# A change to a kernel

A Trainium2 kernel in Tile for eight cores. Each change is traced through the code before it is run; then its result is given, and at the end why.

## The inputs

From the reference program:

~~~python
D_MODEL = 1024
BATCH = 1
SEQ = 512
DEPTH = 2
HEAD_DIM = 64
NA_HEADS = 8
DIFF_HEADS = 4
GQA_Q_HEADS = 8
GQA_KV_HEADS = 2
BRANCH_WIDTH = 512
N_BRANCHES = 3
D_FF = 2816
GRID_W = 64
NA_WIN_ROWS = 8
NA_WIN_COLS = 16
WINDOW = 128
BLOCK = 128
T5_BUCKETS = 32
T5_MAX_DIST = 128
T5_HEADS = DIFF_HEADS + GQA_Q_HEADS
NEG_INF = -1e30
EPS = 1e-6
PROJ_SPLITS = (
    NA_HEADS * HEAD_DIM, NA_HEADS * HEAD_DIM, NA_HEADS * HEAD_DIM,
    DIFF_HEADS * 2 * HEAD_DIM, DIFF_HEADS * 2 * HEAD_DIM, DIFF_HEADS * 2 * HEAD_DIM,
    GQA_Q_HEADS * HEAD_DIM, GQA_KV_HEADS * HEAD_DIM, GQA_KV_HEADS * HEAD_DIM,
)
W_IN_COLS = sum(PROJ_SPLITS)
PROJ_OFFSETS = tuple(sum(PROJ_SPLITS[:i + 1]) for i in range(len(PROJ_SPLITS) - 1))
kernel_name = "hybrid_parallel_gated_encoder"
_drawn_inputs = setup_float32
def setup_float32(seed: int = 0) -> dict:
    key = jax.random.key(0)
    ks = jax.random.split(key, 16)
    def nrm(k, shape, scale):
        return jax.random.normal(k, shape, jnp.float32) * scale
    return {
        "x": nrm(ks[0], (BATCH, SEQ, D_MODEL), 1.0),
        "w_in": nrm(ks[1], (DEPTH, D_MODEL, W_IN_COLS), D_MODEL ** -0.5),
        "w_branch": nrm(ks[2], (DEPTH, N_BRANCHES, BRANCH_WIDTH, D_MODEL), BRANCH_WIDTH ** -0.5),
        "w_gate": nrm(ks[3], (DEPTH, D_MODEL, N_BRANCHES * D_MODEL), D_MODEL ** -0.5),
        "b_gate": nrm(ks[4], (DEPTH, N_BRANCHES * D_MODEL), 0.02),
        "w_o": nrm(ks[5], (DEPTH, D_MODEL, D_MODEL), D_MODEL ** -0.5),
        "norm_g": 1.0 + nrm(ks[6], (DEPTH, 3, D_MODEL), 0.02),
        "final_g": 1.0 + nrm(ks[7], (D_MODEL,), 0.02),
        "ffn_w_gate": nrm(ks[8], (DEPTH, 2, D_MODEL, D_FF), D_MODEL ** -0.5),
        "ffn_w_up": nrm(ks[9], (DEPTH, 2, D_MODEL, D_FF), D_MODEL ** -0.5),
        "ffn_w_down": nrm(ks[10], (DEPTH, 2, D_FF, D_MODEL), D_FF ** -0.5),
        "na_rpb": nrm(ks[11], (DEPTH, NA_HEADS, 2 * NA_WIN_ROWS - 1, 2 * NA_WIN_COLS - 1), 0.1),
        "diff_lambda": nrm(ks[12], (DEPTH, 4, HEAD_DIM), 0.1),
        "diff_subln_g": 1.0 + nrm(ks[13], (DEPTH, 2 * HEAD_DIM), 0.02),
        "gqa_sink": nrm(ks[14], (DEPTH, GQA_Q_HEADS), 0.5),
        "rel_bias_table": nrm(ks[15], (T5_BUCKETS, T5_HEADS), 0.1),
    }
def setup_float32(seed=0):
    import zlib
    import numpy as np
    out = dict(_drawn_inputs(seed))
    spreads = {}
    factors = {'b_gate': 8.0,
     'final_g': 2.855,
     'na_rpb': 6.242,
     'diff_lambda': 2.699,
     'diff_subln_g': 4.578,
     'gqa_sink': 8.0}
    for name, (base, spread) in spreads.items():
        noise = np.random.default_rng([zlib.crc32(name.encode()), seed]).standard_normal(out[name].shape)
        drawn = base * np.exp(spread * noise) if base else spread * noise
        out[name] = __import__('jax').numpy.asarray(drawn.astype(out[name].dtype))
    for name, factor in factors.items():
        out[name] = (out[name] * factor).astype(out[name].dtype)
    return out
def setup_inputs():
    return {k: jnp.asarray(v).astype(jnp.bfloat16) for k, v in setup_float32(0).items()}
~~~

## The kernel

This version passes the check below. Parts that the changes do not touch are left out, as marked.

~~~python
import math
import ml_dtypes
import numpy as np
from concourse import bass, mybir
BF = mybir.dt.bfloat16
F32 = mybir.dt.float32
ALU = mybir.AluOpType
ACT = mybir.ActivationFunctionType
GROUPS = [list(range(8))]
EPS = 1e-6
HT = 256
NEG = -1e30
# ... lines 13 to 32 left out
def _consts():
# ... lines 34 to 43 left out
    par = np.zeros((8, 2), np.float32)
    par[0::2, 0] = 1.0
    par[1::2, 1] = 1.0
    return np.eye(128).astype(bf), onehot, namask, par
def kernel(tc, ins, outs):
    nc = tc.nc
    v, sc, gp, te, sy = nc.vector, nc.scalar, nc.gpsimd, nc.tensor, nc.sync
# ... lines 51 to 65 left out
    ):
        def psum(dtype=F32, n=512):
            return pp.tile([128, n], dtype, tag="ps", name="ps")
        def bc_cols(ap, n):
            return ap.unsqueeze(1).broadcast_to([ap.shape[0], n, ap.shape[1]])
        xa = [sp.tile([128, 2, 1024], BF, tag=f"got{s}", bufs=1, name="xa") for s in range(2)]
# ... lines 72 to 76 left out
        ident = kp.tile([128, 128], BF, name="ident")
        sc.dma_start(out=ident[:], in_=d_ident[:, :])
        grow = kp.tile([8, 128], BF, name="grow")
        sc.dma_start(out=grow[:], in_=ins["norm_g"][0, 0].rearrange("(k p) -> k p", p=128))
        onehot = kp.tile([33, 1024], BF, name="onehot")
        sc.dma_start(out=onehot[:], in_=d_onehot[:, :])
        namask = kp.tile([128, 64], BF, name="namask")
        sc.dma_start(out=namask[:], in_=d_namask[:, :])
# ... lines 85 to 96 left out
        def load_ffn(l, i):
# ... lines 98 to 101 left out
            for c0, ws in ((0, gs), (352, us)):
                for q in range(0, 8, 2):
                    wdma(w[:, q : q + 2, c0 : c0 + 352], ws[:, q : q + 2, :])
# ... lines 105 to 121 left out
        par = kp.tile([128, 2], F32, name="par")
        sy.dma_start(out=par[:], in_=d_par[bass.ds(pid, 1), :].broadcast_to([128, 2]))
# ... lines 124 to 144 left out
        win, wgt, wac, wbb, wo = {}, {}, {}, {}, {}
        def load_attn(l, part):
            if part == 0:
                win[l] = wp.tile([128, 8, 768], BF, tag="win", name=f"win{l}")
            w, src = win[l], ins["w_in"][l]
            def col(c0, off, n):
                for k in range(0, 8, 512 // n):
                    wdma(
                        w[:, k : k + 512 // n, c0 : c0 + n],
# ... lines 154 to 195 left out
        ps = psum()
        for _ in range(8):
            te.matmul(ps[:], lhsT=ones[:], rhs=wake[:], start=True, stop=True)
        inv = kp.tile([8, 1], BF, name="inv")
        v.memset(inv[:], 1.0 / 1024)
        mhalf = kp.tile([128, 2], F32, name="mhalf")
        v.memset(mhalf[:], -0.5)
        scrap = kp.tile([128, 1], F32, name="scrap")
        def warm_table(func):
            sc.activation(scrap[:], mhalf[:, 0:1], func)
        warm_table(ACT.Silu)
        identf = kp.tile([128, 128], F32, name="identf")
        xres = [kp.tile([128, HT], F32, name=f"xres{s}") for s in range(2)]
        g32 = kp.tile([128, 7], F32, name="g32")
# ... lines 210 to 216 stand in the diff
            te.transpose(ps[:, 0:7], graw[:], ident[0:7, 0:7])
            v.tensor_copy(g32[:], ps[:, 0:7])
            v.tensor_scalar(hg32[:], g32[:], 0.5, None, ALU.mult)
            pt = psum(BF, 1024)
            for b in range(4):
                te.transpose(pt[:, b * 128 : (b + 1) * 128], xin[:, b, :], ident[:])
            for s in range(2):
                sc.copy(xres[s][:], pt[:, s * HT : (s + 1) * HT])
                next_xg(s, 1)
        def next_xg(s, gi):
            t = sp.tile([128, HT], F32, tag=f"xgo{s}", bufs=1, name="xgo")
            v.tensor_scalar(t[:], xres[s][:], g32[:, gi : gi + 1], None, ALU.mult)
            xgo[s] = t
        gk = kp.tile([128, 8], F32, name="gk")
        def first_g():
            ps = psum(BF, 1024)
            te.transpose(ps[:, 0:8], grow[:], ident[0:8, 0:8])
            v.tensor_copy(gk[:], ps[:, 0:8])
        def first(s):
            o = Half()
            def turn_x():
                o.bank = [psum(BF, 1024) for _ in range(2)]
                for k in range(8):
                    for b in range(2):
                        c0 = (k % 4) * HT + b * 128
                        te.transpose(
                            o.bank[k // 4][:, c0 : c0 + 128], xa[s][:, b, k * 128 : (k + 1) * 128], ident[:]
                        )
            def scale_x():
                o.xg = sp.tile([128, 8, HT], BF, tag=f"xg{s}", bufs=1, name="xg")
                for k in range(8):
                    src = o.bank[k // 4][:, (k % 4) * HT : (k % 4 + 1) * HT]
                    if k in (0, 1, 2, 4, 6):
                        v.tensor_scalar(o.xg[:, k, :], src, gk[:, k : k + 1], None, ALU.mult)
                    else:
                        sc.activation(o.xg[:, k, :], src, ACT.Copy, scale=gk[:, k : k + 1])
            def norm_x():
                ss = sp.tile([128, 2], F32, tag=f"rct{s}", bufs=1, name="ss")
                for b in range(2):
                    junk = sp.tile([128, 1024], BF, tag=f"yac{s}", bufs=1, name="junk")
                    sc.activation(junk[:], xa[s][:, b, :], ACT.Square, scale=1.0 / 32, accum_out=ss[:, b : b + 1])
                t = sp.tile([128, 2], F32, tag=f"rcu{s}", bufs=1, name="rcu")
# ... lines 259 to 265 stand in the diff
            with tc.collective(
                replica_groups=GROUPS, shared_outs=[d for d, *_ in items], sems=len(items), stream=stream
            ) as cc:
                incs = []
                for sem, (d, s_, mode, pat) in zip(cc.sems, items):
                    incs.append(cc.remote_dma_broadcast_einops(d, s_, remote_sem=sem, **{mode: pat}))
                for sem, inc, (d, *_) in zip(cc.sems, incs, items):
                    cc.wait_inc(sem, inc, acquire=[d])
        def send_x(s, gi, o, src):
            msg = sp.tile([128, HT], BF, tag=f"msg{s}", bufs=1, name="msg")
            v.scalar_tensor_tensor(msg[:], src, hg32[:, gi : gi + 1], xgo[s][:], ALU.mult, ALU.add)
            o.xg = sp.tile([128, 8, HT], BF, tag=f"xg{s}", bufs=1, name="xg")
            bcasts(f"x{s}", [(o.xg[:], msg[:], "repeat", "R p f -> S p R f")])
        def add_term(s, gi, o, src):
            v.scalar_tensor_tensor(xres[s][:], src, 0.5, xres[s][:], ALU.mult, ALU.add)
            o.sq = sp.tile([128, HT], BF, tag=f"sq{s}", bufs=1, name="sq")
            sc.activation(o.sq[:], xres[s][:], ACT.Square)
            o.later = lambda: next_xg(s, gi + 1)
        def send_q(s, o):
            ps = psum()
            te.matmul(ps[:, 0:HT], lhsT=ones[:], rhs=o.sq[:], start=True, stop=True)
            row = sp.tile([1, HT], BF, tag=f"row{s}", bufs=1, name="row")
            sc.copy(row[:], ps[0:1, 0:HT])
            o.sg = sp.tile([8, HT], BF, tag=f"sg{s}", bufs=1, name="sg")
            bcasts(f"q{s}", [(o.sg[:], row[:], "repeat", "R p f -> S (R p) f")])
        def rcol(s, o):
# ... lines 292 to 294 left out
            ps = psum()
            for b in range(2):
                te.matmul(
# ... lines 298 to 300 left out
            v.tensor_scalar(t[:], ps[:, 0:2], EPS, None, ALU.add)
# ... lines 302 to 304 left out
        def rdiag(s, rc):
            dg = sp.tile([128, HT], BF, tag=f"rdg{s}", bufs=1, name="rdg")
            for b in range(2):
                v.tensor_scalar(dg[:, b * 128 : (b + 1) * 128], ident[:], rc[:, b : b + 1], None, ALU.mult)
            return dg
        def rbc(s, dg):
            ps = psum()
            te.matmul(ps[:, 0:HT], lhsT=ones[:], rhs=dg[:], start=True, stop=True)
            r = sp.tile([128, HT], F32, tag=f"r{s}", name="r")
            sc.copy(r[:], ps[:, 0:HT])
            return r
        MS = (128, 128, 96)
        def reduce_mm(got):
            ps = psum()
            for r_ in range(8):
                te.matmul(ps[:, 0:HT], lhsT=ident[:], rhs=got[:, r_, :], start=r_ == 0, stop=r_ == 7)
            return ps
        def ffn_half(s, l, i, inp, pend, first_=False, last=False, during_down=None):
            w, d = wgu[l, i], wd[l, i]
            banks, gus, sis, acts = {}, {}, {}, {}
            def up(j, e):
                if e == 0:
                    banks[j] = psum()
                for k in range(8):
                    te.matmul(
# ... lines 330 to 335 left out
            def up_rest():
                banks[2] = psum()
                for k in range(8):
                    for b in range(2):
                        te.matmul(
# ... lines 341 to 347 left out
            def act_rest(rc):
                si = sp.tile([128, 2, 96], BF, tag=f"sr{s}", bufs=1, name="sr")
                t = sp.tile([128, 2, 96], BF, tag=f"tr{s}", bufs=1, name="tr")
                for b in range(2):
                    c0 = b * 192
                    sc.activation(si[:, b, :], banks[2][:, c0 : c0 + 96], ACT.Silu, scale=rc[:, b : b + 1])
                    v.scalar_tensor_tensor(
                        t[:, b, :], banks[2][:, c0 + 96 : c0 + 192], rc[:, b : b + 1], si[:, b, :], ALU.mult, ALU.mult
                    )
                return t
            def turn_rest(t):
                pt = psum(BF, 1024)
                for b in range(2):
                    te.transpose(pt[0:96, b * 128 : (b + 1) * 128], t[:, b, :], ident[:])
                a = sp.tile([128, HT], BF, tag=f"act{s}2", bufs=1, name="act")
                sc.copy(a[0:96], pt[0:96, 0:HT])
                acts[2] = a
            def gu(j):
                t = sp.tile([128, 2, HT], BF, tag=f"gu{s}", bufs=2, name="gu")
                v.tensor_tensor(t[:], banks[j][:].rearrange("p (e t) -> p e t", e=2), bc_cols(r[:], 2), ALU.mult)
                si = sp.tile([128, HT], BF, tag=f"si{s}", bufs=2, name="si")
                sc.activation(si[:], t[:, 0, :], ACT.Silu)
                gus[j], sis[j] = t, si
            def fin(j):
                a = sp.tile([128, HT], BF, tag=f"act{s}{j}", bufs=1, name="act")
                v.tensor_tensor(a[:], sis[j][:], gus[j][:, 1, :], ALU.mult)
                acts[j] = a
            if first_:
                up(0, 0)
                up(0, 1)
                up_rest()
                rc = rcol(s, inp)
            else:
# ... lines 381 to 413 stand in the diff
                        c0 = (2 * q + e) * 128
                        for j in js:
                            te.matmul(
                                db[q][:, e * HT : (e + 1) * HT],
                                lhsT=d[0 : MS[j], j, c0 : c0 + 128],
                                rhs=acts[j][0 : MS[j], :],
                                start=j == 2 and e == 0,
# ... lines 421 to 433 stand in the diff
                if q == 3:
                    v.tensor_copy(dst[:, 0:HT], db[q][:, 0:HT])
                    sc.copy(dst[:, HT:512], db[q][:, HT:512])
                elif q == 1:
                    v.tensor_copy(dst, db[q][:])
                else:
# ... lines 440 to 445 stand in the diff
            for b in range(2):
                db = [psum(), psum()]
                for j in (2, 0, 1):
                    for m in range(8):
                        te.matmul(
                            db[m // 4][:, (m % 4) * 128 : (m % 4 + 1) * 128],
                            lhsT=d[0 : MS[j], j, m * 128 : m * 128 + 128],
                            rhs=acts[j][0 : MS[j], b * 128 : (b + 1) * 128],
# ... lines 454 to 458 left out
                sc.copy(part[:, 0:4, :].rearrange("p e t -> p (e t)"), db[0][:])
                v.tensor_copy(part[:, 4:8, :].rearrange("p e t -> p (e t)"), db[1][:])
                got = sp.tile([128, 8, 128], BF, tag=f"md{b}", bufs=1, name="gotb")
                bcasts(f"a{b}", [(got[:], part[:], "rearrange", "R p S f -> S p R f")])
                gots.append(got)
            return gots
        def own_turned():
            t = sp.tile([128, 4, 128], F32, tag="sx", bufs=4, name="xt")
            ps = psum()
            for b in range(4):
                te.transpose(
# ... lines 470 to 473 left out
        def final_tail(xt, blocks, got, ch):
            o, n = Half(), len(blocks)
            def red():
                o.ps = psum()
                for b in range(n):
                    for r_ in range(8):
                        te.matmul(
                            o.ps[:, b * 128 : (b + 1) * 128],
                            lhsT=got[:, r_, b * 128 : (b + 1) * 128],
                            rhs=ident[:],
                            start=r_ == 0,
                            stop=r_ == 7,
                        )
            def upd():
                y = sp.tile([128, n, 128], F32, tag="gr", bufs=3, name="y")
                for b, t in enumerate(blocks):
                    v.scalar_tensor_tensor(
                        y[:, b, :], o.ps[:, b * 128 : (b + 1) * 128], 0.5, xt[:, t, :], ALU.mult, ALU.add
                    )
                o.msg_ = sp.tile([128, n * 65], F32, tag=f"ymsg{ch}", bufs=1, name="ymsg")
                v.tensor_tensor(
                    o.msg_[:, 0 : n * 64].bitcast(BF).rearrange("p (b f) -> p b f", b=n), y[:], bc_cols(gfr[:], n), ALU.mult
                )
                ss = o.msg_[:, n * 64 :]
                for b in range(n):
                    junk = sp.tile([128, 128], BF, tag="dsq", name="junk")
                    sc.activation(junk[:], y[:, b, :], ACT.Square, scale=1.0 / 32, accum_out=ss[:, b : b + 1])
                o.out = sp.tile([128, 8, n * 65], F32, tag=f"xg{ch}", bufs=1, name="out")
                bcasts(f"x{ch}", [(o.out[:], o.msg_[:], "repeat", "R p f -> S p R f")])
            def store():
                t = sp.tile([128, n], F32, tag=f"rcu{ch}", bufs=1, name="rf")
                ss = o.out[:, :, n * 64 :]
                v.tensor_reduce(t[:], ss.rearrange("p r b -> p b r"), mybir.AxisListType.X, ALU.add)
                t2 = sp.tile([128, n], F32, tag=f"rcv{ch}", bufs=1, name="rf2")
                gp.tensor_scalar(t2[:], t[:], EPS, None, ALU.add)
                rc = sp.tile([128, n], F32, tag=f"rc{ch}", name="rf3")
                gp.tensor_tensor(rc[:], t2[:], mhalf[:, 0:n], ALU.pow)
                for b, tb in enumerate(blocks):
                    res = sp.tile([128, 8, 128], BF, tag=f"yac{tb % 2}", bufs=1, name="res")
                    src = o.out[:, :, b * 64 : (b + 1) * 64].bitcast(BF)
                    v.tensor_scalar(res[:, 0:6, :], src[:, 0:6, :], rc[:, b : b + 1], None, ALU.mult)
                    sc.activation(res[:, 6:8, :], src[:, 6:8, :], ACT.Copy, scale=rc[:, b : b + 1])
# ... lines 516 to 522 stand in the diff
            o = Half()
# ... lines 524 to 538 stand in the diff
                add_term(s, gi, o, o.ps[:, 0:HT])
            def ssq():
                send_q(s, o)
            o.pre, o.red, o.msg, o.upd, o.ssq = pre, red, msg, upd, ssq
            return o
        nab, bdt, bgt, neglam, subs, hb, nsink, ebs, nraw = {}, None, None, {}, {}, {}, {}, {}, {}
        t5w = None
        def t5_vectors():
            for which, scr in ((0, scr_d), (1, scr_g)):
                vec = sp.tile([128, 1024], BF, tag=f"md{which}", bufs=1, name="vec")
                tb = tabs[:, which : which + 1].broadcast_to([33, 128])
                for hf in range(2):
                    ps = psum()
                    te.matmul(ps[:], lhsT=tb, rhs=onehot[:, hf * 512 : (hf + 1) * 512], start=True, stop=True)
                    sc.activation(vec[:, hf * 512 : (hf + 1) * 512], ps[:], ACT.Copy, scale=8.0)
                sy.dma_start(out=scr[0 : 128 * 1024].rearrange("(p j) -> p j", j=1024), in_=vec[:])
        def t5_load():
            nonlocal t5w, bgt
            t5w = sp.tile([128, 896], BF, tag="vt", bufs=1, name="bdw")
# ... lines 558 to 564 left out
        def t5_end():
            nonlocal bdt
            bdt = kp.tile([128, 768], BF, name="bdt")
            v.tensor_scalar(bdt[:], t5w[:, 128:896], par[:, 0:1], None, ALU.mult)
            v.scalar_tensor_tensor(bdt[:], t5w[:, 0:768], par[:, 1:2], bdt[:], ALU.mult, ALU.add)
# ... lines 570 to 574 left out
        def na_load(l):
            raw = sp.tile([128, 528], BF, tag="yb0" if l == 0 else "nraw1", bufs=1, name="nraw")
# ... lines 577 to 583 left out
        def na_end(l):
            nb = kp.tile([128, 15, 64], BF, name=f"nb{l}")
            for c0 in (0, 31, 62):
                n = min(31, 64 - c0)
                win_ = nraw[l][:, c0 : c0 + 465].rearrange("p (a b) -> p a b", b=31)[:, :, 0:n]
                v.scalar_tensor_tensor(
                    nb[:, :, c0 : c0 + n], win_, 8.0, bc_cols(namask[:, c0 : c0 + n], 15), ALU.mult, ALU.add
# ... lines 591 to 593 left out
            v.tensor_tensor(pr[:], lamw[:, l, 0:4:2, :], lamw[:, l, 1:4:2, :], ALU.mult)
            sm = kp.tile([128, 2], F32, tag="lamsm", name="lamsm")
            v.tensor_reduce(sm[:], pr[:], mybir.AxisListType.X, ALU.add)
            ex = kp.tile([128, 2], F32, tag="lamex", name="lamex")
            sc.activation(ex[:], sm[:], ACT.Exp)
            nl = kp.tile([128, 1], F32, name=f"neglam{l}")
            lam_init = 0.8 - 0.6 * math.exp(-0.3 * l)
            v.scalar_tensor_tensor(nl[:], ex[:, 1:2], -lam_init, ex[:, 0:1], ALU.add, ALU.subtract)
            neglam[l] = nl
            sg_ = kp.tile([128, 1], F32, name=f"subs{l}")
            v.tensor_scalar(sg_[:], subg[:, l : l + 1], 1.0 - lam_init, None, ALU.mult)
            subs[l] = sg_
            h_ = kp.tile([128, 3], F32, name=f"hb{l}")
            v.tensor_scalar(h_[:], bgr[:, l, :], 0.5, None, ALU.mult)
            hb[l] = h_
            ns = kp.tile([128, 1], F32, name=f"nsink{l}")
            v.tensor_scalar(ns[:], sinkr[:, l : l + 1], -1.0, None, ALU.mult)
# ... lines 611 to 614 left out
        def ttr(ps, bias, init, out_s):
            nm = sp.tile([128, 1], F32, tag="nm", bufs=16, name="nm")
            v.tensor_tensor_reduce(
                out=out_s, in0=ps, in1=bias, scale=-0.125, scalar=init, op0=ALU.add, op1=ALU.min, accum_out=nm[:]
            )
            return nm
        def expo(out_s, n, nm, tag):
            p = sp.tile([128, 512], BF, tag="p" + tag, bufs=3, name="p")
            den = sp.tile([128, 1], F32, tag="den", bufs=12, name="den")
            sc.activation(p[:, 0:n], out_s[:, 0:n], ACT.Exp, bias=nm[:], scale=-1.0, accum_out=den[:])
            return p, den
        def diag(den, extra=None):
            ri = sp.tile([128, 1], F32, tag="ri", bufs=12, name="ri")
            v.reciprocal(ri[:], den[:])
            dg = sp.tile([128, 128], BF, tag="dg", bufs=8, name="dg")
            if extra is None:
                v.tensor_scalar(dg[:], ident[:], ri[:], None, ALU.mult)
            else:
                v.tensor_scalar(dg[:], ident[:], ri[:], extra, ALU.mult, ALU.mult)
            return dg
        def turn(p, dg, nb_, tag, eng=None):
            pt = psum()
            for kt in range(nb_):
                te.matmul(
                    pt[:, kt * 128 : (kt + 1) * 128],
                    lhsT=p[:, kt * 128 : (kt + 1) * 128],
                    rhs=dg[:],
                    start=True,
                    stop=True,
                )
            pb = sp.tile([128, 512], BF, tag="pt" + tag, bufs=3, name="pt")
            (eng or sc.copy)(pb[:, 0 : nb_ * 128], pt[:, 0 : nb_ * 128])
# ... lines 647 to 713 stand in the diff
                    gbank[s, b] = psum()
                ps = gbank[s, b]
                for k in range(8) if part is None else range(4 * part, 4 * part + 4):
                    te.matmul(
                        ps[:, 0:HT], lhsT=wgt[l][:, k, b, :], rhs=inp[s].xg[:, k, :], start=k == 0, stop=k == 7
                    )
            def gate_out(s, b):
                gr = sp.tile([128, HT], F32, tag="gr", bufs=3, name="gr")
                v.tensor_tensor(gr[:], gbank[s, b][:, 0:HT], rs[s][:], ALU.mult)
                t_ = sp.tile([128, HT], F32, tag=f"tg{s}{b}", bufs=1, name="tg")
                sc.activation(t_[:], gr[:], ACT.Tanh, bias=hb[l][:, b : b + 1], scale=0.5)
                tg[s, b] = t_
            def one(out, lhsT, rhs):
                te.matmul(out, lhsT=lhsT, rhs=rhs, start=True, stop=True)
            def s_diff(out, s, c, k0, k1):
                one(out, qs[s][64 * c : 64 * c + 64, :], kd[64 * c : 64 * c + 64, k0:k1])
            def s_na(out, t, k0, k1):
                one(out, qa[t // 2][0:64, (t % 2) * 128 : (t % 2) * 128 + 128], kac[0:64, k0:k1])
            def s_gqa(out, t, k0, k1):
                one(out, qa[t // 2][64:128, (t % 2) * 128 : (t % 2) * 128 + 128], kac[64:128, k0:k1])
# ... lines 734 to 743 left out
            def turn_diff(e0, g0, e1_, g1, eng=None):
                pt = psum()
                for kt in range(4):
                    for c, (p, dg) in enumerate(((e0[0], g0), (e1_[0], g1))):
                        te.matmul(
# ... lines 749 to 754 left out
                ab = sp.tile([128, 512], BF, tag="ptd", bufs=2, name="ptd")
                (eng or sc.copy)(ab[:], pt[:])
                return ab
            def pv_diff(ab):
                po = psum()
                for kt in range(4):
                    te.matmul(
                        po[:, 0:128],
                        lhsT=ab[:, kt * 128 : (kt + 1) * 128],
                        rhs=vt[:, kt, 64:192],
# ... lines 765 to 768 left out
            def sub_norm(po):
                sq = sp.tile([128, 128], BF, tag="dsq", name="dsq")
                ss = sp.tile([128, 1], F32, tag="dss", name="dss")
                ob = sp.tile([128, 128], BF, tag="dob", name="dob")
                sc.copy(ob[:], po[:, 0:128])
                v.tensor_tensor_reduce(
                    out=sq[:], in0=po[:, 0:128], in1=ob[:], scale=1.0 / 128, scalar=EPS,
                    op0=ALU.mult, op1=ALU.add, accum_out=ss[:],
                )
                rd = sp.tile([128, 1], F32, tag="drd", name="drd")
                gp.tensor_tensor(rd[:], ss[:], mhalf[:, 0:1], ALU.pow)
                return ob, rd
            def sub_dd(rd):
                dd = sp.tile([128, 128], BF, tag="ddg", name="ddg")
                v.tensor_scalar(dd[:], ident[:], rd[:], None, ALU.mult)
                return dd
            def sub_send(s, ob, dd):
                pq = psum()
                te.matmul(pq[:, 0:128], lhsT=ob[:], rhs=dd[:], start=True, stop=True)
                dmsg = sp.tile([128, 128], BF, tag=f"dmsg{s}", bufs=1, name="dmsg")
                sc.activation(dmsg[:], pq[:, 0:128], ACT.Copy, scale=subs[l][:])
                yb = sp.tile([128, 8, 128], BF, tag=f"yb{s}", bufs=1, name="yb")
                bcasts(f"d{s}", [(yb[:], dmsg[:], "repeat", "R p f -> S p R f")])
                return yb
            def pv(py, half, b, pb, k0, nb_):
                r0, c0 = (0, 0) if half == 0 else (64, 192)
                for kt in range(nb_):
                    te.matmul(
                        py[r0 : r0 + 64, b * 128 : (b + 1) * 128],
                        lhsT=vt[:, k0 + kt, c0 : c0 + 64],
                        rhs=pb[:, kt * 128 : (kt + 1) * 128],
                        start=kt == 0,
                        stop=kt == nb_ - 1,
                    )
            def y_send(s, py):
                ymsg = sp.tile([128, HT], BF, tag=f"ymsg{s}", bufs=1, name="ymsg")
                sc.copy(ymsg[:], py[:, 0:HT])
# ... lines 806 to 812 stand in the diff
                        pa[:, 0:HT], lhsT=wac[l][0:64, r_, :], rhs=yac[0:64, r_, :], start=r_ == 0, stop=r_ == 7
                    )
                    te.matmul(
                        pc[:, 0:HT], lhsT=wac[l][64:128, r_, :], rhs=yac[64:128, r_, :], start=r_ == 0, stop=r_ == 7
                    )
                for h in range(4):
                    te.matmul(
                        pb_[:, 0:HT],
                        lhsT=wbb[l][:, h, :],
                        rhs=yb[:, 2 * h : 2 * h + 2, :].rearrange("p a b -> p (a b)"),
# ... lines 823 to 830 stand in the diff
                    if b == 2:
                        v.tensor_tensor(ms[0][:], ms[0][:], ms[1][:], ALU.add)
                mm = sp.tile([128, HT], BF, tag=f"mm{s}", bufs=1, name="mm")
                v.tensor_tensor(mm[:], ms[0][:], ms[2][:], ALU.add)
                md = sp.tile([128, 8, HT], BF, tag=f"md{s}", bufs=1, name="md")
                bcasts(f"m{s}", [(md[:], mm[:], "repeat", "R p f -> S p R f")])
                return md
            def out_mm(md):
                ps = psum()
                for r_ in range(8):
                    te.matmul(ps[:, 0:HT], lhsT=wo[l][:, r_, :], rhs=md[:, r_, :], start=r_ == 0, stop=r_ == 7)
# ... lines 842 to 866 stand in the diff
            nd0 = ttr(e1[:, 0:256], b_diff(0, 0, 256), BIG, xd[0][:, 0:256])
            nd1 = ttr(e2[:, 0:256], b_diff(0, 0, 256), BIG, xd[1][:, 0:256])
            eg0 = expo(sx_g[0], 257, ng0, "g")
            nn0 = ttr(e1[:, 256:512], b_na(0, 0, 256), BIG, xn[0][:, 0:256])
            nn1 = ttr(e3[:, 0:256], b_na(1, 0, 256), BIG, xn[1][:, 0:256])
            ng1 = ttr(e4[:, 0:256], b_gqa(1, 0, 256), nsink[l][:], sx_g[1][:, 0:256])
            gate_out(0, 0)
            proj(1)
# ... lines 875 to 882 stand in the diff
            s_na(l1[:, 256:512], 0, 256, 512)
            s_gqa(l2[:, 256:384], 1, 256, 384)
# ... lines 885 to 891 stand in the diff
            en0 = expo(xn[0], 512, nn0, "n")
            nn1 = ttr(l3[:, 0:256], b_na(1, 256, 512), nn1[:], xn[1][:, 256:512])
# ... lines 894 to 917 stand in the diff
            pv(py, 0, 1, tn1, 0, 4)
            pv(py, 1, 1, tg1, 0, 3)
            ps_d = [psum(), psum()]
            for c in range(2):
                s_diff(ps_d[c][:], 1, c, 0, 512)
            dd = sub_dd(rd)
            yac0 = y_send(0, py)
            yb0 = sub_send(0, ob, dd)
# ... lines 926 to 928 left out
            ed0 = expo(xd[0], 512, nd0, "d")
            ps_n, ps_g = [psum(), psum()], [psum(), psum()]
            s_na(ps_n[0][:], 2, 0, 512)
            s_gqa(ps_g[0][:, 0:384], 2, 128, 512)
            s_na(ps_n[1][:], 3, 0, 512)
            s_gqa(ps_g[1][:, 0:256], 3, 256, 512)
            nd1 = ttr(ps_d[1][:], b_diff(1, 0, 512), BIG, xd[1][:])
            ed1 = expo(xd[1], 512, nd1, "d")
            gate_out(0, 1)
# ... lines 938 to 965 stand in the diff
            pv(py, 1, 0, tg0, 1, 3)
            pv(py, 1, 1, tg1, 2, 2)
            dd = sub_dd(rd)
            yac1 = y_send(1, py)
# ... lines 970 to 986 stand in the diff
            ta = tail(0, gi, None, got)
            if between:
                between()
            got_b = ffn_half(1, l, i, cur[1], ta, during_down=during_down)
            return [ta, tail(1, gi, None, got_b)]
        def second():
            own_x()
            t5_vectors()
        first_g()
        cur = [first(0), first(1)]
        cur[0].red()
        cur[0].ssq()
        cur[0].upd()
# ... lines 1000 to 1006 left out
        warm_table(ACT.Exp)
# ... lines 1008 to 1012 left out
        for l in range(2):
# ... lines 1014 to 1021 left out
            if l == 0:
# ... lines 1023 to 1025 left out
                warm_table(ACT.Exp)
        got = ffn_half(0, 1, 1, cur[0], cur[1])
        xt = own_turned()
        fa = final_tail(xt, (0, 1), got, 0)
        gots = ffn_half(1, 1, 1, cur[1], fa, last=True)
        fb = [final_tail(xt, (2 + b,), gots[b], 1 - b) for b in range(2)]
        fb[0].red()
        fb[0].msg()
        fa.store()
        fb[1].red()
        fb[1].msg()
        fb[0].store()
        fb[1].store()
~~~

## The check

Each version is built for the chip and then run in the instruction-level simulator with its race detector on. The run must end, and the outputs must be finite and agree with the reference within bounds. A version can fail by a data race, a semaphore race, a deadlock, NaN or inf, wrong values, a read of memory that it has not written, or a refusal by the build. The simulator fills memory that was never written with NaN and refuses most reads of bytes that still belong to an earlier tile. Tile gives a tile its slot at its first write; tiles of one tag take their slots in the order in which the code first writes them, while other ready work may be reordered; a deadlock over slots is found when the kernel is built. The race detector takes semaphore waits and drains, with what follows from them, as order. Queue order serves between TensorE's matmuls and transposes, except in the row-tile case below; on another engine it does not order a compute instruction's write after an earlier compute instruction's read, whatever the distance. It also counts as data races, when nothing orders them, two engines on one PSUM bank and 32-partition quadrant, reads included; two matmuls from different row tiles of one tiling mode into one bank and quadrant; and two Pool instructions in which different Q7 cores both read or both write the same 16 partitions, the cores being counted from each operand's start partition. A wait on an engine's compute instruction covers its earlier compute instructions. Most reads of SBUF or PSUM bytes last written under another tensor's name are refused, padding included.

## Change 1, to the kernel above

~~~diff
--- before.py
+++ after.py
@@ -210,7 +210,10 @@
         hg32 = kp.tile([128, 7], F32, name="hg32")
         xgo = {}
         class Half:
-            pass
+            late = False
+            def nothing(self):
+                pass
+            early = pre = msg = upd = ssq = later = nothing
         def own_x():
             v.tensor_copy(identf[:], ident[:])
             ps = psum(BF, 1024)
@@ -259,7 +262,6 @@
                 gp.tensor_scalar(t[:], ss[:], EPS, None, ALU.add)
                 o.rc = sp.tile([128, 2], F32, tag=f"rc{s}", name="rc")
                 gp.tensor_tensor(o.rc[:], t[:], mhalf[:, 0:2], ALU.pow)
-            o.later = o.pre = o.msg = lambda: None
             o.red, o.upd, o.ssq = turn_x, scale_x, norm_x
             return o
         def bcasts(stream, items):
@@ -381,33 +383,34 @@
                 up_rest()
                 rc = rcol(s, inp)
                 up(0, 0)
+                if pend:
+                    pend.early()
                 up(0, 1)
             dg = rdiag(s, rc)
             tr = act_rest(rc)
-            if pend:
-                pend.pre()
+            late = pend is not None and pend.late
+            now = None if late else pend
+            if now:
+                now.pre()
             r = rbc(s, dg)
             up(1, 0)
             gu(0)
-            if pend:
-                pend.red()
+            if now:
+                now.red()
             turn_rest(tr)
             up(1, 1)
-            if pend:
-                pend.msg()
+            if now:
+                now.msg()
             fin(0)
-            if pend:
-                pend.upd()
+            if now:
+                now.upd()
             gu(1)
-            if pend:
-                pend.later()
+            if now:
+                now.later()
             if last:
                 fin(1)
-                if pend:
-                    pend.ssq()
                 return last_down(d, acts)
             db = [psum() for _ in range(4)]
-            first_mm = True
             for js in ((2, 0), (1,)):
                 for q in range(4):
                     for e in range(2):
@@ -421,13 +424,18 @@
                                 stop=j == 1,
                                 skip_group_check=True,
                             )
-                    if first_mm and q == 2:
-                        first_mm = False
+                    if js[0] == 2 and q == 2:
                         fin(1)
-                        if pend:
-                            pend.ssq()
+                        if now:
+                            now.ssq()
                         if during_down:
                             during_down()
+                if js[0] == 2 and late:
+                    pend.red()
+                    pend.msg()
+                    pend.upd()
+            if late:
+                pend.ssq()
             part = sp.tile([128, 8, HT], BF, tag=f"part{s}", bufs=1, name="part")
             for q in range(4):
                 dst = part[:, 2 * q : 2 * q + 2, :].rearrange("p e t -> p (e t)")
@@ -440,6 +448,8 @@
                     sc.copy(dst, db[q][:])
             got = sp.tile([128, 8, HT], BF, tag=f"got{s}", bufs=1, name="got")
             bcasts(f"a{s}", [(got[:], part[:], "rearrange", "R p S f -> S p R f")])
+            if late:
+                pend.later()
             return got
         def last_down(d, acts):
             gots = []
@@ -516,7 +526,6 @@
                     sy.dma_start(
                         out=outs[0][0, tb * 128 : tb * 128 + 128, :], in_=res[:].rearrange("p r f -> p (r f)")
                     )
-            o.later = o.pre = o.upd = o.ssq = lambda: None
             o.red, o.msg, o.store = red, upd, store
             return o
         def tail(s, gi, mm, got=None):
@@ -524,15 +533,16 @@
             def pre():
                 if got is None:
                     return
-                o.t4 = sp.tile([128, 4, HT], BF, tag=f"yac{s}", bufs=1, name="t4")
-                v.tensor_tensor(o.t4[:], got[:, 0:4, :], got[:, 4:8, :], ALU.add)
+                t4 = sp.tile([128, 4, HT], BF, tag=f"yac{s}", bufs=1, name="t4")
+                v.tensor_tensor(t4[:], got[:, 0:4, :], got[:, 4:8, :], ALU.add)
+                t2 = sp.tile([128, 2, HT], F32, tag="gr2", bufs=1, name="t2")
+                v.tensor_tensor(t2[:], t4[:, 0:2, :], t4[:, 2:4, :], ALU.add)
+                t1 = sp.tile([128, HT], F32, tag="kk", bufs=1, name="t1")
+                v.tensor_tensor(t1[:], t2[:, 0, :], t2[:, 1, :], ALU.add)
+                o.ps = t1
             def red():
                 if got is None:
                     o.ps = mm()
-                    return
-                o.ps = psum()
-                for r_ in range(4):
-                    te.matmul(o.ps[:, 0:HT], lhsT=ident[:], rhs=o.t4[:, r_, :], start=r_ == 0, stop=r_ == 3)
             def msg():
                 send_x(s, gi, o, o.ps[:, 0:HT])
             def upd():
@@ -647,67 +657,64 @@
             return pb
         def attention(l, inp, pend, next_gi):
             w = win[l]
-            kac = sp.tile([128, 512], BF, tag="kac", bufs=1, name="kac")
-            kd = sp.tile([128, 512], BF, tag="kd", bufs=1, name="kd")
+            kk = sp.tile([128, 2, 512], BF, tag="kk", bufs=1, name="kk")
+            kd, kac = kk[:, 0, :], kk[:, 1, :]
             vt = sp.tile([128, 4, 256], BF, tag="vt", bufs=1, name="vt")
             qa, qs, rs, rcs, b1s, b2s = {}, {}, {}, {}, {}, {}
             tg = {}
-            def proj_part(s, bank, c0, e):
+            def proj_part(s, bank, half, c0):
                 for k in range(8):
                     te.matmul(
-                        bank[:, e * HT : (e + 1) * HT],
-                        lhsT=w[:, k, c0 + e * 128 : c0 + e * 128 + 128],
+                        bank[:, half * HT : (half + 1) * HT],
+                        lhsT=w[:, k, c0 : c0 + 128],
                         rhs=inp[s].xg[:, k, :],
                         start=k == 0,
                         stop=k == 7,
                     )
             def proj(s, pend=None):
                 b2s[s], b1s[s] = psum(), psum()
-                proj_part(s, b2s[s], 256, 1)
-                proj_part(s, b1s[s], 0, 1)
+                proj_part(s, b2s[s], 0, 384)
+                proj_part(s, b2s[s], 1, 128)
                 rcs[s] = rcol(s, inp[s])
+                proj_part(s, b1s[s], 0, 256)
                 dg = rdiag(s, rcs[s])
-                proj_part(s, b2s[s], 256, 0)
                 if pend:
-                    proj_part(s, b1s[s], 0, 0)
+                    proj_part(s, b1s[s], 1, 0)
                     pend.pre()
                 rs[s] = rbc(s, dg)
                 if not pend:
-                    proj_part(s, b1s[s], 0, 0)
-            def keep_kd(s):
-                v.tensor_tensor(kd[:, s * HT : (s + 1) * HT], b2s[s][:, HT:512], rs[s][:], ALU.mult)
-            def keep_kac(s):
-                v.tensor_tensor(kac[:, s * HT : (s + 1) * HT], b1s[s][:, HT:512], rs[s][:], ALU.mult)
-            def keep_qd(s):
-                q = sp.tile([128, HT], BF, tag=f"qd{s}", bufs=1, name="qd")
-                v.tensor_tensor(q[:], b2s[s][:, 0:HT], rs[s][:], ALU.mult)
+                    proj_part(s, b1s[s], 1, 0)
+            def keep_k(s):
+                v.tensor_tensor(
+                    kk[:, :, s * HT : (s + 1) * HT],
+                    b2s[s][:].rearrange("p (e t) -> p e t", e=2),
+                    bc_cols(rs[s][:], 2),
+                    ALU.mult,
+                )
+            def keep_q(s):
+                q = sp.tile([128, 2, HT], BF, tag=f"q{s}", bufs=1, name="q")
+                v.tensor_tensor(
+                    q[:], b1s[s][:].rearrange("p (e t) -> p e t", e=2), bc_cols(rs[s][:], 2), ALU.mult
+                )
+                qa[s] = q[:, 1, :]
                 return q
             def pick_qd(s, q):
                 q0 = sp.tile([128, 128], BF, tag=f"q0{s}", bufs=1, name="q0")
-                v.tensor_scalar(q0[:], q[:, 0:128], par[:, 0:1], None, ALU.mult)
+                v.tensor_scalar(q0[:], q[:, 0, 0:128], par[:, 0:1], None, ALU.mult)
                 qs[s] = sp.tile([128, 128], BF, tag=f"qs{s}", bufs=1, name="qs")
-                v.scalar_tensor_tensor(qs[s][:], q[:, 128:256], par[:, 1:2], q0[:], ALU.mult, ALU.add)
-            def keep_qa(s):
-                qa[s] = sp.tile([128, HT], BF, tag=f"qac{s}", bufs=1, name="qac")
-                v.tensor_tensor(qa[s][:], b1s[s][:, 0:HT], rs[s][:], ALU.mult)
-            bvs = {}
+                v.scalar_tensor_tensor(qs[s][:], q[:, 0, 128:256], par[:, 1:2], q0[:], ALU.mult, ALU.add)
             def values(s, bs=(0, 1)):
-                if s not in bvs:
-                    bvs[s] = psum()
-                bv = bvs[s]
                 for b in bs:
+                    bv = psum()
                     for k in range(8):
                         te.matmul(
-                            bv[:, b * 256 : (b + 1) * 256],
+                            bv[:, 0:256],
                             lhsT=inp[s].xg[:, k, b * 128 : (b + 1) * 128],
                             rhs=w[:, k, 512:768],
                             start=k == 0,
                             stop=k == 7,
                         )
-                for b in bs:
-                    sc.activation(
-                        vt[:, 2 * s + b, :], bv[:, b * 256 : (b + 1) * 256], ACT.Copy, scale=rcs[s][:, b : b + 1]
-                    )
+                    sc.activation(vt[:, 2 * s + b, :], bv[:, 0:256], ACT.Copy, scale=rcs[s][:, b : b + 1])
             gbank = {}
             def gate(s, b, part=None):
                 if part in (None, 0):
@@ -806,7 +813,7 @@
                 yac = sp.tile([128, 8, HT], BF, tag=f"yac{s}", bufs=1, name="yac")
                 bcasts(f"y{s}", [(yac[:], ymsg[:], "repeat", "R p f -> S p R f")])
                 return yac
-            def branches(s, yac, yb):
+            def branch_mm(s, yac, yb):
                 pa, pc, pb_ = psum(), psum(), psum()
                 for r_ in range(8):
                     te.matmul(
@@ -823,8 +830,10 @@
                         start=h == 0,
                         stop=h == 3,
                     )
+                return pa, pc, pb_
+            def merge(s, br):
                 ms = []
-                for b, ps in ((0, pa), (2, pc), (1, pb_)):
+                for b, ps in zip((0, 2, 1), br):
                     m_ = sp.tile([128, HT], F32, tag=f"m{b}", name="m")
                     v.scalar_tensor_tensor(m_[:], tg[s, b][:], 1.0, ps[:, 0:HT], ALU.add, ALU.mult)
                     ms.append(m_)
@@ -842,25 +851,24 @@
                 return ps
             proj(0, pend)
             pend.red()
-            keep_kd(0)
+            keep_k(0)
             pend.msg()
             pend.upd()
             values(0)
-            pick_qd(0, keep_qd(0))
-            keep_kac(0)
-            keep_qa(0)
+            q_ = keep_q(0)
+            pick_qd(0, q_)
             for t in range(4):
                 n = GK[t][1] - GK[t][0]
                 v.tensor_copy(sx_g[t][:, n : n + 1], nsink[l][:])
             pend.ssq()
             gate(0, 0)
             e1, e2, e3, e4 = psum(), psum(), psum(), psum()
+            s_gqa(e2[:, 256:512], 0, 0, 256)
             s_diff(e1[:, 0:256], 0, 0, 0, 256)
             s_diff(e2[:, 0:256], 0, 1, 0, 256)
             s_na(e1[:, 256:512], 0, 0, 256)
-            s_gqa(e2[:, 256:512], 0, 0, 256)
+            s_gqa(e4[:, 0:256], 1, 0, 256)
             s_na(e3[:, 0:256], 1, 0, 256)
-            s_gqa(e4[:, 0:256], 1, 0, 256)
             xd = [score_tile("sxd") for _ in range(2)]
             xn = [score_tile("sxn") for _ in range(2)]
             ng0 = ttr(e2[:, 256:512], b_gqa(0, 0, 256), nsink[l][:], sx_g[0][:, 0:256])
@@ -875,8 +883,7 @@
             gg0 = diag(eg0[1])
             pend.later()
             tg0 = turn(eg0[0], gg0, 2, "g")
-            keep_kd(1)
-            keep_kac(1)
+            keep_k(1)
             l1, l2, l3 = psum(), psum(), psum()
             s_diff(l1[:, 0:256], 0, 0, 256, 512)
             s_diff(l2[:, 0:256], 0, 1, 256, 512)
@@ -885,7 +892,6 @@
             s_na(l3[:, 0:256], 1, 256, 512)
             nd0 = ttr(l1[:, 0:256], b_diff(0, 256, 512), nd0[:], xd[0][:, 256:512])
             ed0 = expo(xd[0], 512, nd0, "d")
-            values(1, (0,))
             nd1 = ttr(l2[:, 0:256], b_diff(0, 256, 512), nd1[:], xd[1][:, 256:512])
             ed1 = expo(xd[1], 512, nd1, "d")
             nn0 = ttr(l1[:, 256:512], b_na(0, 256, 512), nn0[:], xn[0][:, 256:512])
@@ -894,24 +900,23 @@
             en1 = expo(xn[1], 512, nn1, "n")
             ng1 = ttr(l2[:, 256:384], b_gqa(1, 256, 384), ng1[:], sx_g[1][:, 256:384])
             eg1 = expo(sx_g[1], 385, ng1, "g")
-            values(1, (1,))
+            values(1)
             gate(0, 1)
             gd0 = diag(ed0[1])
-            qd1 = keep_qd(1)
+            q_ = keep_q(1)
             gd1 = diag(ed1[1], neglam[l][:])
             gn0 = diag(en0[1])
             td = turn_diff(ed0, gd0, ed1, gd1, v.tensor_copy)
             tn0 = turn(en0[0], gn0, 4, "n")
             gn1 = diag(en1[1])
-            pick_qd(1, qd1)
+            gg1 = diag(eg1[1])
             gate(0, 2, 0)
             pod = pv_diff(td)
-            gg1 = diag(eg1[1])
             tn1 = turn(en1[0], gn1, 4, "n", v.tensor_copy)
             tg1 = turn(eg1[0], gg1, 3, "g")
             ob, rd = sub_norm(pod)
+            pick_qd(1, q_)
             gate(0, 2, 1)
-            keep_qa(1)
             py = psum()
             pv(py, 1, 0, tg0, 0, 2)
             pv(py, 0, 0, tn0, 0, 4)
@@ -938,28 +943,29 @@
             nn0 = ttr(ps_n[0][:], b_na(2, 0, 512), BIG, xn[0][:])
             en0 = expo(xn[0], 512, nn0, "n")
             gate(1, 0)
-            gd0 = diag(ed0[1])
+            gate_out(0, 2)
             nn1 = ttr(ps_n[1][:], b_na(3, 0, 512), BIG, xn[1][:])
             en1 = expo(xn[1], 512, nn1, "n")
-            gate_out(0, 2)
             gate(1, 1)
+            gd0 = diag(ed0[1])
             gd1 = diag(ed1[1], neglam[l][:])
+            br = branch_mm(0, yac0, yb0)
             ng0 = ttr(ps_g[0][:, 0:384], b_gqa(2, 128, 512), nsink[l][:], sx_g[2][:, 0:384])
             eg0 = expo(sx_g[2], 385, ng0, "g")
+            md0 = merge(0, br)
             td = turn_diff(ed0, gd0, ed1, gd1)
             gn0 = diag(en0[1])
             ng1 = ttr(ps_g[1][:, 0:256], b_gqa(3, 256, 512), nsink[l][:], sx_g[3][:, 0:256])
             eg1 = expo(sx_g[3], 257, ng1, "g")
             gn1 = diag(en1[1])
-            tn0 = turn(en0[0], gn0, 4, "n", v.tensor_copy)
+            tn0 = turn(en0[0], gn0, 4, "n")
+            gg0 = diag(eg0[1])
             pod = pv_diff(td)
-            gg0 = diag(eg0[1])
-            md0 = branches(0, yac0, yb0)
+            tn1 = turn(en1[0], gn1, 4, "n", v.tensor_copy)
             gg1 = diag(eg1[1])
-            tn1 = turn(en1[0], gn1, 4, "n")
             tg0 = turn(eg0[0], gg0, 3, "g")
+            ob, rd = sub_norm(pod)
             tg1 = turn(eg1[0], gg1, 2, "g")
-            ob, rd = sub_norm(pod)
             py = psum()
             pv(py, 0, 0, tn0, 0, 4)
             pv(py, 0, 1, tn1, 0, 4)
@@ -970,17 +976,20 @@
             yb1 = sub_send(1, ob, dd)
             gate_out(1, 0)
             gate_out(1, 1)
-            gate(1, 2)
-            gate_out(1, 2)
-            warm_table(ACT.Silu)
             t0 = tail(0, next_gi, lambda: out_mm(md0))
             t0.red()
             t0.msg()
             t0.upd()
             t0.later()
-            md1 = branches(1, yac1, yb1)
+            gate(1, 2)
             t0.ssq()
-            t1 = tail(1, next_gi, lambda: out_mm(md1))
+            gate_out(1, 2)
+            warm_table(ACT.Silu)
+            t1 = tail(1, next_gi, lambda: out_mm(t1.md))
+            t1.late = True
+            def early():
+                t1.md = merge(1, branch_mm(1, yac1, yb1))
+            t1.early = early
             return [t0, t1]
         def ffn(l, i, cur, pend, gi, between=None, during_down=None):
             got = ffn_half(0, l, i, cur[0], pend, first_=l == 0 and i == 0)
~~~

### Trace

1. The hunks in order.
 - `Half`: no-op methods `early, pre, msg, upd, ssq, later`, and `late = False`; the lambda defaults in `first` and `final_tail` go.
 - `ffn_half`: `pend.early()` between `up(0,0)` and `up(0,1)`; a late `pend` runs `red/msg/upd` after the `(2, 0)` pass, `ssq` before `part`, `later` after `got`.
 - `tail.pre`: sums in SBUF, with tiles `t4` (`yac{s}`), `t2` (`gr2`, new, 2 KiB) and `t1` (`kk`); the four identity matmuls go.
 - `attention`: `kd`/`kac` become `kk` (2 KiB), `qd`/`qac` become `q{s}`; projection columns are regrouped; `values` takes a bank per block.
 - Score, diag, turn and gate order moves; `branches` splits into `branch_mm` and `merge`; branch work for half 1 moves into the following FFN.

2. `Half`. Does a class function called on an instance get a wrong argument? `nothing(self)` is bound, so `pend.later()` passes self. `tail` and `first` store plain closures on the instance, called without self. `add_term` sets `o.later` before either `now.later()` or the late `pend.later()`. `final_tail` sets `red` and `msg`; its others were no-ops, so removing `pend.ssq()` under `last` loses nothing. Closed.

3. Projection columns. Old bank b2 held column 256 (qd) in half 0 and 384 (kd) in half 1; b1 held 0 (qa) and 128 (kac). New b2: half 0 is 384, half 1 is 128; `keep_k` writes `kk[:, e, ...]`, so e=0 is kd and e=1 is kac, as `kd, kac = kk[:, 0, :], kk[:, 1, :]` names them. New b1: half 0 is 256, half 1 is 0; `pick_qd` reads `q[:, 0, ...]` and `qa[s] = q[:, 1, :]`. They agree. The second group's start clears only bits, per the Trainium skill's PSUM page, so the finished first half keeps its data.

4. Shapes: `kk[:, :, s*256:(s+1)*256]` is [128,2,256], the bank view is [128,2,256], and `bc_cols(rs,2)` is [128,2,256]. One PSUM input on VectorE and SBUF output are legal. For s=0 columns 0–255 of both rows are written, for s=1 columns 256–511. First reads: `s_gqa(e2..., 0, 0, 256)` follows `keep_k(0)`, and `l1` reads 256–512 after `keep_k(1)`. Nothing unwritten is read.

5. Do row tiles mix in a bank? e1 takes `s_diff` c=0 and `s_na`, both rows 0–63. e2 takes `s_gqa` (64–127) and `s_diff` c=1 (64–127). e3 takes rows 0–63 only and e4 rows 64–127 only. l1 and l2 pair likewise. pa (rows 0–63) and pc (64–127) have separate banks. No mixed bank results.

6. Tag `kk`. With a `pend` from an FFN, `proj(0, pend)` runs `pend.pre()`, which first writes `t1`. Then `pend.red()` does nothing, `keep_k(0)` first writes `kk`, and only afterwards `pend.msg()` and `pend.upd()` read `o.ps = t1`. With bufs=1, does that lock? `keep_k(0)` cannot take the slot until the two `scalar_tensor_tensor` reads of t1 have run. Their other inputs:
 - `msg`: hg32 and `xgo[1]`, written by an earlier `next_xg`.
 - `upd`: `xres[1]`.
 - Outputs: tag `msg1`, not used before or released by an older broadcast; tag `xg1`, whose readers are the earlier FFN half; tag `sq1`, not used before or read by an older `send_q`.
 None needs `kk`, `q` or a PSUM bank. As ready work they can go ahead of the blocked `keep_k(0)`, the release follows, and `kk` takes the slot. First-write order t1 then kk is code order. There is delay but no cycle on the printed lines.

7. Are stale bytes read in `kk`? t1 covers 1024 B of 2048. `keep_k` writes every byte that the scores read, under `kk`. Later t1 tiles in the FFN halves come after all attention reads of `kd`/`kac`, and `t1[:, 0:HT]` is wholly written. `t2` sums `t4` pairs 0,1 with 2,3, then those two, so all eight `got` rows are counted once. Closed.

8. Tag `q{s}` gives "q0" and "q1"; `q0{s}` gives "q00" and "q01", and the names do not meet. "q0" in `bcasts` is a stream. `q` lives until the last `s_na`/`s_gqa` of its half; it is rewritten only next layer.

9. Late path, half 0 of the second FFN. `early` runs `branch_mm(1, yac1, yb1)` and `merge`, which reads `tg[1,0..2]`; `gate_out(1,2)` was issued in `attention`. Is `yac1` overwritten first? Only `tail(1).pre` uses it, and for this tail `got is None`, so `pre` is skipped. `t1.md` exists before the late `red()`, which calls `out_mm(t1.md)`. `msg` sets `xg1`, `ssq` sets `sg1`, both within `ffn_half(0)`; `ffn_half(1, ..., cur[1], ta)` reads them afterwards. `gate(1, 2)` reads the old `xg1` before the late `msg` claims that tag.

10. Banks. The pool line is left out; the chip has 8 banks. In `early`: banks[0], banks[2], pa, pc, pb_ make 5, and rcol's bank is quickly read. In the late stretch: db holds 4, `out_mm` makes 5, and `send_q` follows. In attention's second half, gbank[0,1], gbank[0,2], two ps_d, two ps_n and two ps_g make 8; before gate(1,0), nd0 and nd1 free ps_d and `gate_out(0,1)` frees one more. At `branch_mm(0)`: gbank[1,0], gbank[1,1], two ps_g and three more make 7; `merge` frees three before `turn_diff`. No holder waits on a later bank.

11. Down loop. `if js[0] == 2 and q == 2: fin(1)` fires once, before pass `(1,)` reads `acts[1]`. The late `red` writes its own bank, so the partial sums in `db` keep their bits. `during_down` still runs.

12. `merge`: `zip((0, 2, 1), br)` matches pa, pc, pb_; `ms[0]+ms[1]` then `ms[2]` is the old sum. `gate_out(0,2)` now precedes `md0 = merge(0, br)`, and `tg[0,1]` came earlier. Live `dg` tiles peak at 6 of 8.

13. `values(1)` uses `rcs[1]` from `proj(1)`, and writes `vt` blocks 2 and 3 before `pv_diff` reads all four. `pick_qd(1, q_)` precedes `s_diff(..., 1, c, 0, 512)`. Engine order is Tile's to enforce through these tile accesses.

14. Forecast: no fault is met. The riskiest new access is `t1` sharing the single `kk` slot with a `kk` first written before t1's last reads in code; step 6 closes it, because `v.scalar_tensor_tensor(msg[:], src, ...)` and `add_term` need nothing from `kk`. The remaining risk is that slot and unseen space totals.

Verdict before the run: it passes the check (chance of passing: 75 in 100).

### Result

The version deadlocked.

~~~text
concourse.bass_interp.DeadlockException: Deadlock detected!
Tile kk_663 (needed by I-719, InstTensorTensor from kernel.py::688) is waiting for a slot of tag 'kk' (without tag= or offset=, a tile's tag is its name) of pool 'work' (bufs=1); all of that tag's slots are held by t1_713.
Tile win1_1315 (needed by I-1316, InstDMACopy from kernel.py::87) is waiting for a slot of tag 'win' of pool 'wts' (bufs=1); all of that tag's slots are held by win0_230.
If the tiles on a line above must be live at the same time, raise bufs= for their tag or give some of them another tag.
Core 0, ins I-721, InstTensorScalarPtr from kernel.py::278 deadlocked waiting for instruction I-719, InstTensorTensor from kernel.py::688 to start in instruction I-721
Core 0, ins I-726, InstRemoteDMABroadcastHostgenTriggerAnt from kernel.py::273 deadlocked waiting for instruction I-721, InstTensorScalarPtr from kernel.py::278 to complete in instruction I-726
Core 0, ins I-727, InstRemoteWaitInc from kernel.py::275 deadlocked waiting for instruction I-726, InstRemoteDMABroadcastHostgenTriggerAnt from kernel.py::273 to complete in instruction I-727
Core 0, ins I-728, InstTensorScalarPtr from kernel.py::282 deadlocked waiting for instruction I-721, InstTensorScalarPtr from kernel.py::278 to start in instruction I-728
Core 0, ins I-730, InstActivation from kernel.py::284 deadlocked waiting for instruction I-728, InstTensorScalarPtr from kernel.py::282 to complete in instruction I-730
Core 0, ins I-740, InstActivation from kernel.py::717 deadlocked waiting for instruction I-730, InstActivation from kernel.py::284 to start in instruction I-740
Core 0, ins I-750, InstActivation from kernel.py::717 deadlocked waiting for instruction I-740, InstActivation from kernel.py::717 to start in instruction I-750
Core 0, ins I-752, InstTensorTensor from kernel.py::696 deadlocked waiting for instruction I-728, InstTensorScalarPtr from kernel.py::282 to start in instruction I-752
[cut]
~~~

## Trying a fix

Step 6 saw that `t1` and `kk` share the one slot of tag `kk`, but took it that the readers of `t1` could go ahead. The message shows otherwise: `kk_663`, needed by I-719 (line 688, `keep_k`), waits for `t1_713`, and I-721 (line 278, `send_x`) waits for I-719 to start. I-728 (line 282, `add_term`) stands behind I-721. In code, `pend.pre()` writes `t1`, `keep_k(0)` writes `kk`, and only then do `pend.msg()` and `pend.upd()` read `t1`. All are VectorE work, and by the message I-721 and I-728 can start only after I-719, so the slot's release stands behind its waiter. The line at fault is `t1` with `tag="kk"`. The `win1_1315` line is likely a consequence. The sum needs storage that `keep_k` does not claim. Adding in place in `t2` supplies it without new space and keeps the order of calls. The printed message is cut.

~~~diff
--- before.py
+++ after.py
@@ -538,7 +538,6 @@
                 t2 = sp.tile([128, 2, HT], F32, tag="gr2", bufs=1, name="t2")
                 v.tensor_tensor(t2[:], t4[:, 0:2, :], t4[:, 2:4, :], ALU.add)
-                t1 = sp.tile([128, HT], F32, tag="kk", bufs=1, name="t1")
-                v.tensor_tensor(t1[:], t2[:, 0, :], t2[:, 1, :], ALU.add)
-                o.ps = t1
+                v.tensor_tensor(t2[:, 0, :], t2[:, 0, :], t2[:, 1, :], ALU.add)
+                o.ps = t2[:, 0, :]
             def red():
                 if got is None:
~~~

Tag `kk` then holds only attention keys, so I-719 has no holder queued behind it. `t2` now lives until `upd`, but every printed `pre` is followed by its own `msg` and `upd` before the next `pre` claims `gr2`. The addition overwrites exactly the elements that it reads, and no space is added. The remaining risk is a second fault hidden behind this one, chiefly in the late half with weight slots whose loads are left out. Chance of passing: 80 in 100.

The patched version passed the check.

The run confirms that no deadlock is left once `kk` has no `t1` in its slot; the patched version was not run on a chip. The patch cures the fault and keeps the whole change. Moving `keep_k(0)` after `pend.upd()` would also put the reads of `t1` first; that was not run. "overwrites exactly the elements that it reads" is false: it also reads `t2[:, 1, :]`, which stays.

## Why change 1 failed

A single-slot tag passes on only after the last use of its holder, so no use of the holder may stand behind the write that waits for the slot, in its engine's queue or through another wait. For I-719 and I-721 the rule follows from bufs=1 and the order of VectorE's queue, in which by the message I-721 can start only after I-719. Before the change the sum lay in a PSUM bank from `psum()`, and `kd` and `kac` had tags of their own, so `keep_k`'s predecessors never waited for the tail's readers.

On a chip. The build stops while the instructions are being ordered, so no program exists and nothing reaches a chip.

The trace in hindsight. Step 6 found the exact place and asked "With bufs=1, does that lock?", then closed it wrongly: "As ready work they can go ahead of the blocked `keep_k(0)`". It checked the readers' inputs and the slots of their outputs, but not the order in which one engine issues them. That other ready work may be reordered is a permission, not a promise, and nothing printed guaranteed that these reads would overtake. Step 14 repeated the claim while ranking this as the riskiest access.

The count of 7 in step 10 holds, but the number of pool slots is not printed, so the counts alone did not rule out a bank lock. The patched version passed, so no bank lock was met.

Two side remarks are wrong without bearing on the result. Step 12 puts the peak of live `dg` tiles at 6; in the order of the code it is 3, with `gd0`, `gd1` and `gn0` of the first half. Step 9 says that only `tail(1).pre` uses `yac1`; `junk` in `norm_x` and `res` in `store` use that tag too, but before the first attention and at the end of the kernel.

To carry over. When a change gives two tiles one single-slot tag, check that no use of the first tile stands behind the first write of the second, in the same engine's queue or through a chain of waits. If such a use comes later in the code on the same engine, do not count on the scheduler to move it ahead.
